# A change to a kernel

A Trainium2 kernel in raw Bass. Each change is traced through the code before it is run; then its result is given, and at the end why.

## The inputs

From the reference program:

~~~python
D_MODEL = 1024
BATCH = 1
SEQ = 512
DEPTH = 1
DEC_BATCH = 8
DEC_SEQ = 1
PAST_LEN = 4096
PAGE_SIZE = 128
PLE_DIM = 256
A_WIDTH = D_MODEL
A_GROUPS = 8
A_GROUP_DIM = A_WIDTH // A_GROUPS
A_CHUNK = 128
GLA_HEADS = 4
GLA_DK = D_MODEL // 2 // GLA_HEADS
GLA_DV = D_MODEL // GLA_HEADS
GLA_RANK = 16
GLA_TAU = 16.0
GLA_CHUNK = 16
PEER_HEADS = 8
PEER_NKEYS = 128
PEER_N = PEER_NKEYS * PEER_NKEYS
PEER_DKEY = 256
PEER_TOPK = 16
PEER_BLOCK = 128
DEEPNORM_ALPHA = (2.0 * DEPTH) ** 0.25
DEEPNORM_BETA = (8.0 * DEPTH) ** -0.25
LN_EPS = 1e-5
IN_SIZES = (A_WIDTH, A_WIDTH, GLA_HEADS * GLA_DK, GLA_HEADS * GLA_DK, GLA_HEADS * GLA_DV, GLA_HEADS * GLA_DV, GLA_RANK, D_MODEL, D_MODEL)
IN_COLS = sum(IN_SIZES)
kernel_name = 'hybrid_gmlp_gla_peer_decoder_step'
_drawn_inputs = setup_inputs
def setup_inputs(seed: int = 0) -> dict:
    key = jax.random.key(seed)
    ks = jax.random.split(key, 32)
    def nrm(k, shape, scale):
        return jax.random.normal(k, shape, jnp.float32) * scale
    return {
        'x_prompt': nrm(ks[0], (BATCH, SEQ, D_MODEL), 1.0),
        'x_sample': nrm(ks[1], (DEC_BATCH, DEC_SEQ, D_MODEL), 1.0),
        'state_gla': nrm(ks[2], (DEPTH, DEC_BATCH, GLA_HEADS, GLA_DK, GLA_DV), 0.5),
        'p_prompt': nrm(ks[3], (DEPTH, BATCH, SEQ, PLE_DIM), 1.0),
        'p_sample': nrm(ks[4], (DEPTH, DEC_BATCH, DEC_SEQ, PLE_DIM), 1.0),
        'w_in': nrm(ks[5], (DEPTH, D_MODEL, IN_COLS), D_MODEL ** -0.5),
        'w_s': nrm(ks[6], (DEPTH, A_GROUPS, A_CHUNK, A_CHUNK), A_CHUNK ** -0.5),
        'b_s': 1.0 + nrm(ks[7], (DEPTH, A_GROUPS, A_CHUNK), 0.1),
        'ln_v_g': 1.0 + nrm(ks[8], (DEPTH, A_WIDTH), 0.05),
        'ln_v_b': nrm(ks[9], (DEPTH, A_WIDTH), 0.02),
        'w_gk': nrm(ks[10], (DEPTH, GLA_RANK, GLA_HEADS * GLA_DK), GLA_RANK ** -0.5),
        'b_gk': nrm(ks[11], (DEPTH, GLA_HEADS * GLA_DK), 0.1),
        'gla_norm_g': 1.0 + nrm(ks[12], (DEPTH, GLA_DV), 0.05),
        'w_br_a': nrm(ks[13], (DEPTH, A_WIDTH, D_MODEL), A_WIDTH ** -0.5),
        'w_br_b': nrm(ks[14], (DEPTH, GLA_HEADS * GLA_DV, D_MODEL), (GLA_HEADS * GLA_DV) ** -0.5),
        'w_o': nrm(ks[15], (DEPTH, D_MODEL, D_MODEL), DEEPNORM_BETA * D_MODEL ** -0.5),
        'ln1_g': 1.0 + nrm(ks[16], (DEPTH, D_MODEL), 0.05),
        'ln1_b': nrm(ks[17], (DEPTH, D_MODEL), 0.02),
        'peer_wq': nrm(ks[18], (DEPTH, D_MODEL, PEER_HEADS * PEER_DKEY), D_MODEL ** -0.5),
        'peer_keys': nrm(ks[19], (DEPTH, PEER_HEADS, 2, PEER_NKEYS, PEER_DKEY // 2), (PEER_DKEY // 2) ** -0.5),
        'peer_u': nrm(ks[20], (DEPTH, PEER_N, D_MODEL), D_MODEL ** -0.5),
        'peer_v': nrm(ks[21], (DEPTH, PEER_N, D_MODEL), DEEPNORM_BETA),
        'ln2_g': 1.0 + nrm(ks[22], (DEPTH, D_MODEL), 0.05),
        'ln2_b': nrm(ks[23], (DEPTH, D_MODEL), 0.02),
        'w_pe': nrm(ks[24], (DEPTH, PLE_DIM, D_MODEL), PLE_DIM ** -0.5),
        'w_pg': nrm(ks[25], (DEPTH, D_MODEL, D_MODEL), D_MODEL ** -0.5),
    }
def setup_inputs(seed=0):
    import zlib
    import numpy as np
    out = dict(_drawn_inputs(seed))
    spreads = {}
    factors = {'ln_v_b': 2.857, 'ln2_b': 3.224}
    for name, (base, spread) in spreads.items():
        noise = np.random.default_rng([zlib.crc32(name.encode()), seed]).standard_normal(out[name].shape)
        drawn = base * np.exp(spread * noise) if base else spread * noise
        out[name] = __import__('jax').numpy.asarray(drawn.astype(out[name].dtype))
    for name, factor in factors.items():
        out[name] = (out[name] * factor).astype(out[name].dtype)
    return out
~~~

## The kernel

This version passes the check below. Parts that the changes do not touch are left out, as marked.

~~~python
import math
from contextlib import ExitStack
import concourse.bass as bass
from concourse import mybir
F32 = mybir.dt.float32
U32 = mybir.dt.uint32
ALU = mybir.AluOpType
ACT = mybir.ActivationFunctionType
AX = mybir.AxisListType
D = 1024
T, S = 512, 8
N = T + S
NT = T // 128
KC = D // 128
G = 8
H, DK, DV, RANK = 4, 128, 256, 16
PH, NK, TOPK = 8, 128, 16
# ... lines 18 to 29 left out
ROUTE_PARTS = 7
# ... lines 31 to 36 left out
SAMPLE_ROUTES_AT = 21
SAMPLE_DOTS_AT, SAMPLE_SUMS_AT = 26, 28
# ... lines 39 to 43 left out
def cols(j):
    return slice(128 * j, 128 * j + rows(j))
def local(j):
    return slice(128 * (j % 2), 128 * (j % 2) + 128) if j < NT else slice(256, CW)
# ... lines 48 to 51 left out
def weave(a, b):
    out, done = [], 0
    for i, e in enumerate(a):
        out.append(e)
# ... lines 56 to 59 left out
def mixers(g):
    j0, j1 = TILES[g][:2]
    q = columns(g, "q")
    out = [("job", g, "low", 0)] + q[:2] + [("job", g, "decay", h) for h in range(H)] + [("soft", g)] + q[2:]
# ... lines 64 to 85 left out
    vln = [("vln", j, part) for j in TILES[g] for part in range(2)]
    out += weave(ua, vln)
    out += weave(columns(g, "ga"), [("job", g, "z", half, j) for j in TILES[g] for half in range(2)])
# ... lines 89 to 92 left out
def queries(g):
    return [("job", g, "wq", i, j) for i in range(PH) for j in TILES[g]]
# ... lines 95 to 99 left out
def spread_over(events, first, last):
    table, total, run = {}, sum(cost(e) for e in events), 0.0
    start = first[0] * TOPK + first[1]
    n = last[0] * TOPK + last[1] - start + 1
    for e in events:
        at = start + min(int(run / total * n), n - 1)
        table.setdefault(divmod(at, TOPK), []).append(e)
        run += cost(e)
    return table
def turn(g, name, j):
# ... lines 110 to 137 stand in the diff
    wq2 = queries(1)
    behind = spread_over(wq[2:] + mixers(1) + second + wq2[:1], (-1, 0), (13, 6))
    behind.update(spread_over(wq2[1:], (13, 10), (15, 15)))
    for j, at in REST_AT.items():
        for k, e in enumerate(rest(j)):
            behind.setdefault((at, k + 2), []).append(e)
    choices = choices_at()
    for n in range(-1, ITERS + 1):
        for k in range(TOPK):
            if n == SAMPLE_DOTS_AT and k % 2 == 0:
# ... lines 148 to 157 stand in the diff
                out.append(("y", n // PH - 1))
            if n > 2 * PH and n % PH == 1 and k in (1, 3):
                out.append(("x2", n // PH - 1, k // 2))
            if n == X2_OF_FIRST and k in (9, 11):
                out.append(("x2", 0, k // 2 - 4))
            if n in range(ITERS) and k == 1:
                out.append(("weights", n))
                if n % 2:
                    out.append(("spread", n // 2))
            if n >= 1 and k % 4 == 3:
                out.append(("sums", n - 1, k - 3))
# ... lines 169 to 173 left out
        if n + 1 < ITERS:
            out.append(("gelu", n + 1))
    out += [("y", NT - 1)] + [("x2", NT - 1, part) for part in range(2)] + rest(NT - 1)
    return out
PLAN = plan()
JOB = {e: n for n, e in enumerate(e for e in PLAN if e[0] == "job")}
ON_DVE = ("kv", "ot", "outer", "brb", "z", "bra", "wo", "pe", "row", "ssum")
# ... lines 181 to 185 left out
def stream_of(g):
    order = [(name, 2 if name in ("q", "k") else 4) for name in ("q", "k", "v", "r", "gb", "brb", "va", "ua", "ga", "bra")]
    out = [(g, name, i) for name, n in order for i in ((2, 3, 0, 1) if name == "gb" else range(n))]
    out += [(g, "wo", i, half) for i in range(2) for half in range(2)]
    return out + [(g, "wq", i, half) for i in range(PH // 2) for half in range(2)]
# ... lines 191 to 196 left out
ROUTE = numbers(e[1:3] for e in PLAN if e[0] == "route" and e[3] == 0)
LN = numbers(e[:2] for e in PLAN if e[0] in ("vln", "x1", "x2") and e[2] == 0)
X2 = numbers(e[1] for e in PLAN if e[0] == "x2" and e[2] == 0)
REST = numbers(e[4] for e in PLAN if e[0] == "job" and e[2:4] == ("pe", 3))
PT_IN = {j: sum(16 if i == NT else 128 for i in list(REST)[:REST[j] + 1]) for j in REST}
U_SAMPLE, V_SAMPLE = (SAMPLE_DOTS_AT + 1) * TOPK, (SAMPLE_SUMS_AT - 1) * TOPK
def u_number(n, k):
    before = k // 2 + 1 if n == SAMPLE_DOTS_AT + 1 else S if n > SAMPLE_DOTS_AT else 0
# ... lines 205 to 207 left out
def v_number(n, k):
    before = 4 * (1 + k // 8) if n == SAMPLE_SUMS_AT - 1 else S if n >= SAMPLE_SUMS_AT else 0
# ... lines 210 to 212 left out
def places(first, total, more):
    free, out, uses, holder = list(range(first)), [], {}, {}
    for m in range(total):
        free = more.get(m, []) + free
        slot = free.pop(0)
        out.append((slot, uses.get(slot, 0), holder.get(slot)))
        uses[slot], holder[slot] = uses.get(slot, 0) + 1, m
        free.append(slot)
# ... lines 221 to 228 left out
def decoder_step(nc, x_all, x_t, state, p_t, w_blk, w_gkl, w_gk, b_gk, ws_t, ws0, b_s, lnv_g, lnv_b, gn_g,
                 w_o, ln1_g, ln1_b, w_q, keys_t, u_tab, v_tab, ln2_g, ln2_b, w_pe, w_pg,
                 y_all, st_p, st_s, cv_p, cv_s):
    with ExitStack() as ctx:
        def sem(name):
            return ctx.enter_context(nc.semaphore(name))
        def tensor(name, shape, dt=F32):
            return ctx.enter_context(nc.sbuf_tensor(name, shape, dt))
# ... lines 237 to 241 left out
        def at(off, *shape, dtype=F32):
# ... lines 243 to 257 left out
        keysT = take(2 * PH, NK)
# ... lines 259 to 274 left out
        scores = onehot.rearrange("p a b c -> p (a b c)")[:, 0:2 * NK].rearrange("p (a b) -> p a b", a=2)
        cand = onehot.rearrange("p a b c -> p (a b c)")[:, 2 * NK:2 * NK + TOPK * TOPK]
        qT = take(2, 128)
# ... lines 278 to 286 left out
        knatS = at(o_at + 1024, H, 128)[0:S]
        kpad = at(O_L, S, 128)[0:S]
        S0 = at(O_X1 + 2 * D, S, DV)
# ... lines 290 to 292 left out
        wpg = [at(O_RING, KC, 512), at(O_QK, KC, 512)]
        sg, pT = at(O_RING + 4096, D), at(O_RING + 5120, 2, 128)
        wpe = at(O_X, 2, D)
        x2T = at(O_L, KC, 128)
        idxS, gatesS = at(O_L + 1024, 2, TOPK, dtype=U32), at(O_L + 1056, 2, TOPK)
        idxT, gateT = at(O_L + 1088, PAIR, dtype=U32), at(O_L + 1120, PAIR)
        wpad = at(O_L + 1280, S, S)
        hS, aS = (at(O_L + 1344 + S * i, S) for i in range(2))
        qS = at(O_L + 1392, 2, 256)
        vbuf += [at(O_WS + D * i, D) for i in range(2)]
        ubuf.append(at(O_WS + 2 * D, D))
        vbuf += ubuf
        hS2 = at(O_L + 1376, 2, S)
        def values(j):
            return x1[:, 2 + j % 2, :] if j < NT else x1[:, NT, :]
        def q_of(j, h):
            return Q[j % 2][:, h, :] if j < NT else qS[:, h, :]
        ident = tensor("ident", [128, 128])
# ... lines 311 to 318 left out
        top, ex, iota16 = (tensor(n, [128, TOPK]) for n in ("top", "ex", "iota16"))
# ... lines 320 to 322 left out
        bnR, mvR = tensor("bnR", [128, 2, 6]), tensor("mvR", [128, 2, 2])
        sdR, rsR = tensor("sdR", [128, 2]), tensor("rsR", [128, 2])
# ... lines 325 to 327 left out
        soft = tensor("soft", [128, 3])
# ... lines 329 to 337 left out
        R = ctx.enter_context(nc.psum_tensor("R", [128, 512], F32))
        XD = ctx.enter_context(nc.psum_tensor("XD", [128, 1024], F32))
        x_in = [sem(f"x_in{i}") for i in range(KC // 2)]
        x2_in, gl_in, small_in, row_in, ws_in = (sem(n) for n in ("x2_in", "gl_in", "small_in", "row_in", "ws_in"))
        blk_in = [sem(f"blk_in{i}") for i in range(RING)]
        lnv_in, ln1_in, ln2_in, keys_in = (sem(n) for n in ("lnv_in", "ln1_in", "ln2_in", "keys_in"))
        xr_in = [sem(f"xr_in{j}") for j in range(NT + 1)]
        wpg_in, wpe_in, pt_in = sem("wpg_in"), sem("wpe_in"), sem("pt_in")
        s0_in, s0_out = sem("s0_in"), sem("s0_out")
        const_ok, cst_v, pool_chain, act_chain, dve_chain = (sem(n) for n in (
            "const_ok", "cst_v", "pool_chain", "act_chain", "dve_chain"))
        pj_done, pj_act, pj_dve = sem("pj_done"), sem("pj_act"), sem("pj_dve")
        soft_part, mid_ok, fac_ok, ent_ok, e_ok, qk_ok = (sem(n) for n in (
            "soft_part", "mid_ok", "fac_ok", "ent_ok", "e_ok", "qk_ok"))
# ... lines 352 to 359 stand in the diff
            "u_used", "v_used", "h_ok", "g_ok", "w_ok", "wpv_ok", "ap_ok", "y_done", "y_read"))
        hs_ok, gs_ok, wpad_ok, ids_ok = (sem(n) for n in ("hs_ok", "gs_ok", "wpad_ok", "ids_ok"))
        x3_ok, cv_out, stp_out, y_out = (sem(n) for n in ("x3_ok", "cv_out", "stp_out", "y_out"))
        block = ctx.enter_context(nc.Block())
        @block.sync
        def _(sp):
# ... lines 366 to 388 left out
            for i in range(KC // 2):
                c = slice(2 * i, 2 * i + 2)
# ... lines 391 to 403 left out
            sp.dma_start(keysT, keys_t).then_inc(keys_in, 16)
            both = {}
            for s, b in enumerate(STREAM):
                both.setdefault(last_job(b), []).append(s)
            rest_order = list(REST)
            for e in PLAN:
                if e[0] == "job":
# ... lines 411 to 416 left out
                    if e == ("job", 1, "wq", PH - 1, NT):
# ... lines 418 to 474 left out
        def _(pool):
            pool.memset(ident[:, :], 0.0).then_inc(pool_chain, 1)
# ... lines 477 to 500 left out
            for n in range(-1, ITERS + 1):
                if n + 1 < ITERS:
                    pool.wait_ge(route_ok, ROUTE[divmod(n + 1, PH)] + 1)
                if n == SAMPLE_DOTS_AT:
                    pool.wait_ge(ids_ok, 2)
                if n >= 1:
                    pool.wait_ge(idxv_ok, (n - 1) // 2 + 1)
# ... lines 508 to 522 left out
        def _(act):
# ... lines 524 to 528 left out
            def evacuate(e):
# ... lines 530 to 533 left out
                if name == "low":
                    act.activation(gkl[:, 0:ng], src[0:RANK, 0:ng], ACT.Copy).then_inc(pj_act, 1)
                elif name == "decay":
                    act.activation(logT[:, i, 0:ng], src[:, 0:ng], ACT.Identity, bias=bgk[:, i:i + 1]).then_inc(pj_act, 1)
                elif name in ("q", "k"):
                    act.activation(qkT[:, (0 if name == "q" else H) + 2 * i + c, 0:ng], src[:, 0:ng], ACT.Copy,
                                   scale=DK ** -0.5 if name == "q" else 1.0).then_inc(pj_act, 1)
# ... lines 541 to 550 left out
                elif name == "v":
                    p = rows(c)
                    act.activation(values(c)[0:p, BC * i:BC * i + BC], src[0:p, 0:BC], ACT.Copy).then_inc(pj_act, 1)
# ... lines 554 to 558 left out
                elif name == "wq":
                    p = rows(c)
                    if c == NT:
                        act.wait_ge(x1_ok, NT + 1)
                        b = slice(i % 4 * 32, i % 4 * 32 + 32)
                        act.activation(qS[b, i // 4, :], src[b, 0:256], ACT.Copy).then_inc(pj_act, 1)
                        return
                    if g:
                        act.wait_ge(qt_done, ROUTE[c - 2, PH - 1] + 1)
                    act.activation(q_of(c, i), src[:, 0:256], ACT.Copy).then_inc(pj_act, 1)
                elif name == "att":
                    act.wait_ge(att_ok, 2 * c + i + 1)
                    act.activation(knat, src[:, 256:512].rearrange("p (a b) -> p a b", a=2), ACT.Copy).then_inc(pj_act, 1)
# ... lines 572 to 574 left out
                elif name == "sk":
                    act.activation(knatS, src[0:S, :].rearrange("p (a b) -> p a b", a=H), ACT.Copy).then_inc(pj_act, 1)
                elif name == "os":
                    head_outputs(NT, i, 1, S, src)
                elif name in ("t1", "t2"):
                    p = rows(c)
                    dst = x1T[:, 4 * i:4 * i + 4, local(c)] if name == "t1" else x2T[:, 4 * i:4 * i + 4, 0:p]
                    act.activation(dst, src.rearrange("p (a b) -> p a b", a=4)[:, :, 0:p], ACT.Copy).then_inc(pj_act, 1)
# ... lines 583 to 586 left out
            def soft_logs(g):
# ... lines 588 to 590 left out
                link(act.activation(tmp, tmp, ACT.Exp, scale=-1.0))
                act.activation(tmp, tmp, ACT.Ln, bias=1.0).then_inc(soft_part, 1)
            def decays(j):
                g = group(j)
                if j == TILES[g][0]:
                    act.wait_ge(mid_ok, g + 1)
                    f = slice(2 * g, 2 * g + 2 + g)
                    act.activation(fac[:, f, :], fac[:, f, :], ACT.Exp, scale=1.0 / TAU).then_inc(fac_ok, 1)
                if j == NT:
                    act.activation(egT[:, :, :], logT[:, :, 256:CW], ACT.Exp, scale=1.0 / TAU).then_inc(e_ok, 1)
# ... lines 601 to 603 left out
                for h in range(H):
                    act.activation(Ep[:, h, :], logT[:, h, local(j)], ACT.Exp, scale=1.0 / TAU,
                                   bias=mid[:, j, 0, h:h + 1])
                    last = act.activation(Em[:, h, :], logT[:, h, local(j)], ACT.Exp, scale=-1.0 / TAU,
                                          bias=mid[:, j, 1, h:h + 1])
                last.then_inc(e_ok, 1)
            def head_outputs(j, first, n, p, src):
                for i in range(n):
                    last = act.activation(oN[j % 2][0:p, first + i, :], src[0:p, i * DV:(i + 1) * DV], ACT.Square,
                                          accum_out=ss[0:p, j % 2, first + i:first + i + 1])
                link(last)
# ... lines 615 to 632 stand in the diff
                    act.wait_ge(v_used, v_number(2 * m - 3, TOPK - 1) + 1)
                act.wait_ge(ap_ok, 2)
                for j in range(4):
                    b = slice(32 * j, 32 * j + 32)
                    dst = wpadV[m % 2].rearrange("p a b -> p (a b)").rearrange("p (c x) -> p c x", c=4)
                    last = act.activation(dst[b, :, 8 * j:8 * j + 33 * 7 + 1:33],
                                          wT[b, m % 2, :].rearrange("p (c i) -> p c i", c=4), ACT.Copy)
                last.then_inc(wpv_ok, 1)
            act.wait_ge(small_in, 32)
            for e in PLAN:
                what, args = e[0], e[1:]
                if what == "job":
                    if e in ACT_DONE:
                        evacuate(e)
                elif what == "soft":
                    soft_logs(*args)
                elif what == "decays":
                    decays(*args)
                elif what == "rms":
                    j = args[0]
                    p = rows(j)
                    act.wait_ge(ms_ok, j + 1)
                    act.activation(sdO[0:p, :], ss[0:p, j % 2, :], ACT.Sqrt).then_inc(sdo_ok, 1)
                elif what in ("vln", "x1", "x2") and args[1] == 0:
                    p, i = rows(args[0]), int(what == "x2")
                    act.wait_ge(var_ok, LN[what, args[0]] + 1)
# ... lines 659 to 664 stand in the diff
                    act.activation(hact[:, n % 2, :], hraw[:, n % 2, :], ACT.Gelu_apprx_tanh).then_inc(g_ok, 1)
                elif what == "spread":
                    spread(*args)
                elif what == "sample dot" and args[0] == S - 1:
                    act.wait_ge(hs_ok, 1)
                    act.activation(aS, hS, ACT.Gelu_apprx_tanh).then_inc(gs_ok, 1)
        @block.vector
        def _(v):
# ... lines 673 to 682 left out
            v.tensor_scalar(aP.rearrange("p (c j i) -> p c j i", c=4, j=4),
                            ident[:, :].rearrange("p (j c i) -> p c j i", c=4, j=4), ALPHA, None, ALU.mult).then_inc(ap_ok, 1)
            def constants():
                v.wait_ge(ws_in, 16)
                v.wait_ge(row_in, 48)
                v.tensor_tensor(wsT, wsT, mask.unsqueeze(1).broadcast_to([128, G, 128]), ALU.mult).then_inc(cst_v, 1)
                v.tensor_copy(bs0[:, :, :], bsrow.rearrange("p (a b) -> p a b", a=G)[:, :, 0:1].broadcast_to(
                    [1, G, S])).then_inc(cst_v, 1)
                v.tensor_tensor(dg[:, :, :], ident[0:S, 0:S].unsqueeze(1).broadcast_to([S, G, S]),
                                w00[:, :].unsqueeze(2).broadcast_to([S, G, S]), ALU.mult).then_inc(cst_v, 1)
            def scan(g):
                v.wait_ge(soft_part, g + 1)
                ng = NG[g]
                link(v.scalar_tensor_tensor(out=logT[:, :, 0:ng], in0=logT[:, :, 0:ng], scalar=0.0, in1=rT[:, 0:H, 0:ng],
                                            op0=ALU.min, op1=ALU.subtract))
                for j in TILES[g][:2]:
                    for h in range(H):
                        c = logT[:, h, local(j)]
                        count(v.tensor_tensor_scan(c, ones, c, 0.0, ALU.mult, ALU.add))
# ... lines 702 to 705 left out
                for j in (j0, j1):
                    m = column(128 * (j % 2) + 63)
                    count(v.tensor_scalar(mid[:, j, 0, :], m, -1.0 / TAU, None, ALU.mult))
                    count(v.tensor_scalar(mid[:, j, 1, :], m, 1.0 / TAU, None, ALU.mult))
                if g:
                    count(v.tensor_copy(fac[:, NT, :], column(63)))
                count(v.tensor_tensor(fac[:, j1, :], column(255), column(191), ALU.subtract))
                link(v.tensor_tensor(fac[:, j0, :], column(127), column(63), ALU.subtract))
                link(v.tensor_tensor(fac[:, j0, :], fac[:, j0, :], column(191), ALU.add))
                v.sem_inc(mid_ok, 1)
            def decayed(j):
# ... lines 717 to 719 left out
                if j == TILES[1][0]:
                    v.wait_ge(fac_ok, 2)
                    for h in range(H):
                        count(v.tensor_scalar(Sst[:, h, :], Sst[:, h, :], fac[:, NT, h:h + 1], None, ALU.mult))
# ... lines 724 to 727 left out
                count(v.tensor_tensor(qkT[:, 0:H, local(j)], qkT[:, 0:H, local(j)], Ep, ALU.mult))
                link(v.tensor_tensor(qkT[:, H:2 * H, local(j)], qkT[:, H:2 * H, local(j)], Em, ALU.mult))
                v.sem_inc(qk_ok, 1)
            def output_norm(j):
                p = rows(j)
                v.wait_ge(pj_act, ACT_DONE["job", group(j), "o", 1, j] if j < NT else ACT_DONE["job", 1, "os", H - 1, NT])
                v.tensor_scalar(ss[0:p, j % 2, :], ss[0:p, j % 2, :], 1.0 / DV, EPS, ALU.mult, ALU.add).then_inc(ms_ok, 1)
                v.wait_ge(sdo_ok, j + 1)
                link(v.reciprocal(ss[0:p, j % 2, :], sdO[0:p, :]))
                v.tensor_tensor(oN[j % 2][0:p], oN[j % 2][0:p], ss[0:p, j % 2, :].unsqueeze(2).broadcast_to([p, H, DV]),
                                ALU.mult).then_inc(on_ok, 1)
            def sample_head(h):
# ... lines 740 to 743 left out
                v.tensor_tensor(kpad, knatS[:, h, :].unsqueeze(1).broadcast_to([S, S, 128]),
                                ident[0:S, 0:S].unsqueeze(2).broadcast_to([S, S, 128]), ALU.mult).then_inc(kpad_ok, 1)
                v.tensor_copy(qpad[:, :, :].rearrange("p a b -> p (a b)")[:, 0:S * S:S + 1],
                              qkT[:, h, 256:CW]).then_inc(kpad_ok, 1)
            def layernorm(what, j, part):
                p, i = rows(j), int(what == "x2")
                t = values(j)[0:p] if what == "vln" else x1[0:p, j, :]
                if part == 0:
# ... lines 752 to 755 left out
                    elif j == NT:
                        v.wait_ge(pj_dve, DVE_DONE["job", 1, "ssum", 1, 1])
# ... lines 758 to 768 left out
                v.wait_ge(sd_ok, LN[what, j] + 1)
# ... lines 770 to 775 left out
            def combine(e):
# ... lines 777 to 821 left out
                if name == "z":
# ... lines 823 to 825 left out
                    v.tensor_tensor(t, t, src[:, 0:4 * p].rearrange("p (a b) -> p a b", a=4), ALU.mult).then_inc(pj_dve, 1)
                    return
                if name == "row":
# ... lines 829 to 832 left out
                    v.tensor_tensor_reduce(out=t, in0=t, in1=src, scale=1.0, scalar=0.0, op0=ALU.mult, op1=ALU.add,
                                           accum_out=hS2[:, c, i:i + 1]).then_inc(pj_dve, 1)
# ... lines 835 to 840 left out
                if name == "ssum":
                    t = x1[0:S, NT, 512 * i:512 * i + 512]
                    if c:
                        v.wait_ge(pj_dve, DVE_DONE["job", 1, "ssum", i, 0])
                    v.scalar_tensor_tensor(out=t, in0=t, scalar=1.0 if c else ALPHA, in1=src[0:S, :], op0=ALU.mult,
                                           op1=ALU.add).then_inc(pj_dve, 1)
                    return
                if name == "brb":
                    v.wait_ge(pj_act, ACT_DONE["job", g, "gb", i, c])
                    t = gbT[:, 2 * i + c, 0:NG[g]]
                    v.tensor_tensor(t, t, src[:, 0:NG[g]], ALU.mult).then_inc(pj_dve, 1)
                elif name == "bra":
                    v.wait_ge(pj_act, ACT_DONE["job", g, "ga", i, c])
                    t, b = gaT[:, 2 * i + c, 0:NG[g]], gbT[:, 2 * i + c, 0:NG[g]]
                    v.tensor_tensor(t, t, src[:, 0:NG[g]], ALU.mult).then_inc(pj_dve, 1)
                    v.wait_ge(pj_dve, n)
                    v.tensor_tensor(t, t, b, ALU.add).then_inc(m_ok, 1)
                elif name == "wo":
# ... lines 859 to 861 left out
                    v.scalar_tensor_tensor(out=t, in0=t, scalar=ALPHA, in1=src[0:p, 0:256], op0=ALU.mult,
                                           op1=ALU.add).then_inc(pj_dve, 1)
                else:
# ... lines 865 to 867 left out
                    v.tensor_tensor(s, s, src[0:p, 0:256], ALU.mult).then_inc(pj_dve, 1)
# ... lines 869 to 876 left out
            def route(j, h, part):
                p, r, q = 128, ROUTE[j, h], q_of(j, h)
                if part == 0:
                    last = h if j < NT else 4 * h + 3
                    v.wait_ge(pj_act, ACT_DONE["job", group(j), "wq", last, j])
                    count(v.bn_stats(bnR[0:p, 0, :], q[0:p, 0:128]))
                    link(v.bn_stats(bnR[0:p, 1, :], q[0:p, 128:256]))
                    count(v.bn_aggr(mvR[0:p, 0, :], bnR[0:p, 0, :]))
                    link(v.bn_aggr(mvR[0:p, 1, :], bnR[0:p, 1, :]))
                    v.tensor_scalar(mvR[0:p, :, 1:2], mvR[0:p, :, 1:2], EPS, None, ALU.add).then_inc(varr_ok, 1)
# ... lines 887 to 899 stand in the diff
                    top16(vals[0:p, 1, :], inds[0:p, 1, :], scores[0:p, 1, :])
                    v.tensor_copy(indf[0:p], inds[0:p])
                elif part == 4:
                    link(v.tensor_tensor(cand[0:p].rearrange("p (a b) -> p a b", a=TOPK),
                                         vals[0:p, 0, :].unsqueeze(2).broadcast_to([p, TOPK, TOPK]),
                                         vals[0:p, 1, :].unsqueeze(1).broadcast_to([p, TOPK, TOPK]), ALU.add))
                    top16(top[0:p], topi[0:p], cand[0:p])
                    link(v.tensor_scalar(soft[0:p, 0:1], top[0:p, 0:1], -1.0, None, ALU.mult))
                    v.sem_inc(exp_in, 1)
                elif part == 5:
# ... lines 910 to 915 left out
                    link(v.tensor_tensor(onehot[0:p], onehot[0:p],
                                         indf[0:p].unsqueeze(2).broadcast_to([p, 2, TOPK, TOPK]), ALU.mult))
                    link(v.tensor_reduce(e12[0:p], onehot[0:p], AX.X, ALU.add))
                else:
                    v.wait_ge(exp_ok, r + 1)
                    link(v.reciprocal(soft[0:p, 2:3], soft[0:p, 1:2]))
                    m = (j * PH + h) % AHEAD
                    gate_out, idx_out = (gates[:, m, :], idx[:, m, :]) if j < NT else (gatesS[:, h, :], idxS[:, h, :])
                    v.tensor_scalar(gate_out[0:p], ex[0:p, :], soft[0:p, 2:3], None, ALU.mult)
                    link(v.scalar_tensor_tensor(out=idx_out[0:p], in0=e12[0:p, 0, :], scalar=float(NK),
                                                in1=e12[0:p, 1, :], op0=ALU.mult, op1=ALU.add))
                    v.sem_inc(route_ok, 1)
                    if j < NT and h % 2:
                        pair = (j * PH + h) // 2
                        if pair >= 4:
                            v.wait_ge(v_used, v_number(2 * (pair - 4) + 1, TOPK - 1) + 1)
                        v.transpose(idxV[pair % 4][:, :], idx[:, m - 1:m + 1, :].rearrange("p a b -> p (a b)")).then_inc(
                            idxv_ok, 1)
            def dot(n, k):
                m = u_number(n, k)
                if n % PH == 0 and k == 0:
                    v.wait_ge(x1_ok, n // PH + 1)
                    link(v.tensor_copy(XD[:, :], x1[:, n // PH, :]))
# ... lines 939 to 941 left out
                v.tensor_tensor_reduce(out=t, in0=t, in1=XD[:, :], scale=1.0, scalar=0.0, op0=ALU.mult,
                                       op1=ALU.add, accum_out=hraw[:, n % 2, k:k + 1]).then_inc(u_used, 1)
# ... lines 944 to 946 left out
            def weights(n):
                m, part = n // 2, slice(n % 2 * TOPK, n % 2 * TOPK + TOPK)
                v.wait_ge(g_ok, n + 1)
                link(v.tensor_tensor(wgt[:, m % 2, part], hact[:, n % 2, :], gates[:, n % AHEAD, :], ALU.mult))
# ... lines 951 to 954 left out
            for e in PLAN:
                what, args = e[0], e[1:]
                if what == "job":
                    if e in DVE_DONE and e[2] != "row":
                        combine(e)
                    if e[2] == "att":
                        v.wait_ge(pj_done, JOB[e] + 1)
                        v.tensor_tensor(attS, PJ[:, JOB[e] % BANKS, 0:256].rearrange("p (a b) -> p a b", a=2),
                                        mask.unsqueeze(1).broadcast_to([128, 2, 128]), ALU.mult).then_inc(att_ok, 1)
                elif what == "scan":
# ... lines 965 to 992 left out
                elif what == "sample weights":
                    v.wait_ge(gs_ok, 1)
                    v.wait_ge(ids_ok, 2)
                    v.tensor_tensor(wpad.rearrange("p a b -> p (a b)")[:, 0:S * S:S + 1], aS, gateT[:, FIRST:32],
                                    ALU.mult).then_inc(wpad_ok, 1)
        @block.tensor
        def _(pe):
            mm = nc.tensor.matmul
# ... lines 1001 to 1004 left out
            def job(e):
# ... lines 1006 to 1078 left out
                elif name == "kv":
                    pe.wait_ge(pj_act, ACT_DONE["job", g, "att", i, c])
                    for a in range(2):
                        h = 2 * i + a
                        last = mm(out[:, a * DV:(a + 1) * DV], knat[:, a, :], values(c)[:, h * DV:(h + 1) * DV], start=True,
                                  stop=True)
                elif name == "ot":
                    p = rows(c)
                    pe.wait_ge(on_ok, c + 1)
                    for a in range(4):
                        k = 4 * i + a
                        last = nc.tensor.transpose(out[:, a * 128:a * 128 + p],
                                                   oN[c % 2][0:p, k // 2, k % 2 * 128:k % 2 * 128 + 128], ident[0:p, 0:p])
                elif name == "sk":
                    for h in range(H):
                        last = nc.tensor.transpose(out[0:S, h * 128:(h + 1) * 128], qkT[:, H + h, 256:CW], ident[:, :])
                elif name == "outer":
                    pe.wait_ge(kpad_ok, 2 * i + 1)
                    for b in (2 * c, 2 * c + 1):
                        last = mm(out[:, b % 2 * DV:(b % 2 + 1) * DV], kpad[:, b, :], values(NT)[0:S, i * DV:(i + 1) * DV],
                                  start=True, stop=True)
                elif name == "os":
                    pe.wait_ge(kpad_ok, 2 * i + 2)
                    pe.wait_ge(s0_new, S * (i + 1))
                    for b in range(S):
                        last = mm(out[0:S, 0:DV], qpad[:, b, :], S0[:, b, :], start=b == 0, stop=b == S - 1)
                elif name == "z":
# ... lines 1106 to 1108 left out
                    for a in range(4):
# ... lines 1110 to 1112 left out
                        mm(out[:, a * p:(a + 1) * p], values(c)[0:p, k * 128:(k + 1) * 128], w, start=True, stop=False)
                        last = mm(out[:, a * p:(a + 1) * p], ones[0:1, :], b, start=False, stop=True)
                elif name in ("t1", "t2"):
# ... lines 1116 to 1120 left out
                    for a in range(4):
                        k = 4 * i + a
                        last = nc.tensor.transpose(out[:, a * 128:a * 128 + p], x1[0:p, c, k * 128:(k + 1) * 128],
                                                   ident[0:p, 0:p])
                elif name == "row":
                    pe.wait_ge(x1_ok, NT + 1)
                    last = mm(out, ident[0:S, i:i + 1].broadcast_to([S, 128]), x1[0:S, NT, 512 * c:512 * c + 512], start=True,
                              stop=True)
                elif name == "ssum":
                    pe.wait_ge(wpad_ok, 1)
                    for b in range(4 * c, 4 * c + 4):
# ... lines 1132 to 1134 left out
                        last = mm(out[0:S, :], wpad[:, b, :], vbuf[slot][:, 512 * i:512 * i + 512], start=b % 4 == 0,
                                  stop=b % 4 == 3)
                else:
# ... lines 1138 to 1141 left out
                        pe.wait_ge(pj_dve, DVE_DONE["job", g, "ot", 1, TILES[g][-1]])
                    w = ring[block_of(g, name, i)]
                    for k in range(KC):
                        last = mm(out[:, 0:ng], w[:, k, 128 * c:128 * c + 128], src[:, k, 0:ng], start=k == 0,
                                  stop=k == KC - 1)
                last.then_inc(pj_done, 1)
# ... lines 1148 to 1174 stand in the diff
                if first:
                    if j:
                        pe.wait_ge(y_read, j)
                    pe.wait_ge(ap_ok, 2)
                    for s in range(2):
                        mm(Y[:, s, :], aP, x1[:, j, 512 * s:512 * s + 512], start=True, stop=False)
                if d % PAIR == 0:
# ... lines 1182 to 1186 left out
                for s in range(2):
                    for i, slot in enumerate(four):
                        g = tokens_of((d + i) % PAIR)
                        c = g // 8
                        last = mm(Y[32 * c:32 * c + 32, s, :], wpadV[d // PAIR % 2][:, g, :],
                                  vbuf[slot][:, 512 * s:512 * s + 512], start=False, stop=final)
                        if s == 1:
                            last.then_inc(v_used, 1)
                if final:
                    pe.wait_ge(v_used, v_number(n, k + 3) + 1)
                    pe.sem_inc(y_done, 1)
            pe.wait_ge(const_ok, 5)
            for e in PLAN:
# ... lines 1200 to 1207 stand in the diff
    import numpy as np
    import concourse.bacc as bacc
    from concourse.bass_utils import run_bass_kernel_spmd
    a = {k: np.asarray(t) for k, t in inputs.items()}
    def chunked(w, width):
        r, c = w.shape
# ... lines 1214 to 1218 left out
    for name in BLOCKS:
# ... lines 1220 to 1226 left out
        blocks.append(chunked(src[:, c:c + BC], BC)[0])
    x_all = np.concatenate([a["x_prompt"][0], a["x_sample"][:, 0]])
    p_all = np.concatenate([a["p_prompt"][0, 0], a["p_sample"][0, :, 0]])
    ins = {
# ... lines 1231 to 1246 left out
        "keys_t": a["peer_keys"][0].reshape(2 * PH, NK, 128).transpose(2, 0, 1),
# ... lines 1248 to 1255 left out
    for name, t in ins.items():
        arrays[f"in_{name}"] = np.ascontiguousarray(t)
        aps.append(nc.dram_tensor(f"in_{name}", t.shape, F32, kind="ExternalInput").ap())
    for name, shape in outs.items():
        aps.append(nc.dram_tensor(f"out_{name}", shape, F32, kind="ExternalOutput").ap())
# ... lines 1261 to 1267 left out
~~~

## The check

Each version is built for the chip and then run in the instruction-level simulator with its race detector on. The run must end, and the outputs must be finite and agree with the reference within bounds. A version can fail by a data race, a semaphore race, a deadlock, NaN or inf, wrong values, a read of memory that it has not written, or a refusal by the build. The simulator fills memory that was never written with NaN and refuses most reads of bytes that still belong to an earlier tile. The race detector takes semaphore waits and drains, with what follows from them, as order. Queue order serves between TensorE's matmuls and transposes, except in the row-tile case below; on another engine it does not order a compute instruction's write after an earlier compute instruction's read, whatever the distance. It also counts as data races, when nothing orders them, two engines on one PSUM bank and 32-partition quadrant, reads included; two matmuls from different row tiles of one tiling mode into one bank and quadrant; and two Pool instructions in which different Q7 cores both read or both write the same 16 partitions, the cores being counted from each operand's start partition. A wait on an engine's compute instruction covers its earlier compute instructions. Most reads of SBUF or PSUM bytes last written under another tensor's name are refused, padding included.

## Change 1, to the kernel above

~~~diff
--- before.py
+++ after.py
@@ -110,28 +110,30 @@
     return [("job", g, name, half, j) for half in range(2)]
 def rest(j):
     return turn(1, "t2", j) + [("job", 1, w, s, j) for s in range(4) for w in ("pg", "pe")]
+def choice(j, h):
+    parts = [("route", j, h, part) for part in range(ROUTE_PARTS)]
+    return parts[:2] + [("q turn", j, h), ("scores", j, h)] + parts[2:]
 def choices_at():
     table = {}
+    def put(events, step, slots):
+        for e, k in zip(events, slots):
+            table.setdefault(divmod(TOPK * step + k, TOPK), []).append(e)
     for r in range(1, ITERS):
-        packed = r - 3 in range(SAMPLE_ROUTES_AT - 1, SAMPLE_ROUTES_AT + 2)
-        for part in range(ROUTE_PARTS):
-            if r == 1:
-                at = TOPK * (r - 2) + part
-            elif packed:
-                at = TOPK * (r - 3) + PH + part
-            else:
-                at = TOPK * (r - 3) + PH + 2 * part
-            table.setdefault(divmod(at, TOPK), []).append(("route", *divmod(r, PH), part))
+        if r == 1:
+            put(choice(0, 1), -1, (1, 2, 2, 3, 4, 5, 6, 7, 8))
+        elif r - 3 in range(SAMPLE_ROUTES_AT - 1, SAMPLE_ROUTES_AT + 2):
+            put(choice(*divmod(r, PH)), r - 3, (8, 9, 10, 11, 12, 13, 14, 15, 15))
+        else:
+            put(choice(*divmod(r, PH)), r - 3, (5, 7, 8, 10, 12, 14, 16, 18, 20))
     for half in range(2):
-        for part in range(ROUTE_PARTS):
-            table[SAMPLE_ROUTES_AT + half, part] = [("route", NT, half, part)]
-    table[SAMPLE_ROUTES_AT + 1, ROUTE_PARTS] = [("samples",)]
+        put(choice(NT, half), SAMPLE_ROUTES_AT + half, (0, 1, 2, 3, 4, 5, 6, 7, 7))
+    put([("samples",)], SAMPLE_ROUTES_AT + 1, (7,))
     return table
 def plan():
     x1 = [[("x1", j, part) for part in range(2)] for j in range(NT + 1)]
     wo, wq = out_rows(0), queries(0)
     out = mixers(0) + wo[:7] + x1[0][:1] + wo[7:] + x1[0][1:] + turn(0, "t1", 0) + wq[:1]
-    out += [("route", 0, 0, part) for part in range(ROUTE_PARTS)]
+    out += choice(0, 0)
     out += x1[1] + turn(0, "t1", 1) + wq[1:2]
     second = out_rows(1) + [e for j in TILES[1] for e in x1[j]]
     second += [e for j in TILES[1] for e in turn(1, "t1", j)]
@@ -148,10 +150,10 @@
                 out.append(("sample dot", k // 2))
             if n == SAMPLE_SUMS_AT and k == 0:
                 out.append(("sample weights",))
-            if n == SAMPLE_SUMS_AT and k in (3, 11):
-                out += [("job", 1, "ssum", s, k // 8) for s in range(2)]
-            if n == SAMPLE_SUMS_AT and k in (13, 15):
-                out.append(("x2", NT, k // 2 - 6))
+            if n == SAMPLE_SUMS_AT and k in (4, 6, 12, 14):
+                out.append(("job", 1, "ssum", k % 8 // 2 - 2, k // 8))
+            if n == SAMPLE_SUMS_AT + 1 and k in (5, 7):
+                out.append(("x2", NT, k // 2 - 2))
             if n + 1 < ITERS:
                 out.append(("dots", n + 1, k))
             if n > PH and n % PH == 1 and k == 1:
@@ -352,8 +354,8 @@
         att_ok, s_ok, ms_ok, sdo_ok, on_ok, kpad_ok, s0_new = (sem(n) for n in (
             "att_ok", "s_ok", "ms_ok", "sdo_ok", "on_ok", "kpad_ok", "s0_new"))
         var_ok, sd_ok, vn_ok, m_ok, x1_ok, x2_ok = (sem(n) for n in ("var_ok", "sd_ok", "vn_ok", "m_ok", "x1_ok", "x2_ok"))
-        varr_ok, sdr_ok, qn_ok, qt_done, qt_ok, s_done, sc_ok, exp_in, exp_ok, route_ok, idxv_ok = (sem(n) for n in (
-            "varr_ok", "sdr_ok", "qn_ok", "qt_done", "qt_ok", "s_done", "sc_ok", "exp_in", "exp_ok", "route_ok", "idxv_ok"))
+        varr_ok, sdr_ok, nmr_ok, qn_ok, qt_done, qt_ok, s_done, sc_ok, exp_in, exp_ok, route_ok, idxv_ok = (sem(n) for n in (
+            "varr_ok", "sdr_ok", "nmr_ok", "qn_ok", "qt_done", "qt_ok", "s_done", "sc_ok", "exp_in", "exp_ok", "route_ok", "idxv_ok"))
         u_in = [sem(f"u_in{i}") for i in range(len(ubuf))]
         v_in = [sem(f"v_in{i}") for i in range(len(vbuf))]
         u_used, v_used, h_ok, g_ok, w_ok, wpv_ok, ap_ok, y_done, y_read = (sem(n) for n in (
@@ -615,18 +617,30 @@
                 act.activation(oN[j % 2][0:p, first:first + n, :], src[0:p, 0:n * DV].rearrange("p (a b) -> p a b", a=n),
                                ACT.Copy).then_inc(pj_act, 1)
             def route(j, h, part):
-                p, r = 128, ROUTE[j, h]
-                if part == 1:
+                r, q = ROUTE[j, h], q_of(j, h)
+                if part == 0:
                     act.wait_ge(varr_ok, r + 1)
-                    act.activation(sdR[0:p, :], mvR[0:p, :, 1:2].rearrange("p a b -> p (a b)"), ACT.Sqrt).then_inc(sdr_ok, 1)
-                elif part == 2:
-                    act.wait_ge(qt_done, r + 1)
-                    act.activation(qT[:, :, 0:p], R[:, 0:256].rearrange("p (a b) -> p a b", a=2)[:, :, 0:p],
-                                   ACT.Copy).then_inc(qt_ok, 1)
+                    act.activation(sdR[:, :], mvR[:, :, 1:2].rearrange("p a b -> p (a b)"), ACT.Sqrt).then_inc(sdr_ok, 1)
+                elif part == 1:
+                    act.wait_ge(nmr_ok, r + 1)
+                    for i in range(2):
+                        half = q[:, 128 * i:128 * i + 128]
+                        act.activation(half, half, ACT.Identity, scale=rsR[:, i:i + 1],
+                                       bias=mvR[:, i, 0:1]).then_inc(qn_ok, 1)
                 elif part == 5:
                     act.wait_ge(exp_in, r + 1)
-                    act.activation(ex[0:p, :], top[0:p, :], ACT.Exp, bias=soft[0:p, 0:1],
-                                   accum_out=soft[0:p, 1:2]).then_inc(exp_ok, 1)
+                    act.activation(ex[:, :], top[:, :], ACT.Exp, bias=soft[:, 0:1],
+                                   accum_out=soft[:, 1:2]).then_inc(exp_ok, 1)
+            def turned(j, h):
+                r = ROUTE[j, h]
+                act.wait_ge(qt_done, r + 1)
+                act.activation(qT, R[:, 0:256].rearrange("p (a b) -> p a b", a=2), ACT.Copy).then_inc(qt_ok, 1)
+            def take_scores(j, h):
+                r = ROUTE[j, h]
+                act.wait_ge(s_done, r + 1)
+                if r:
+                    act.wait_ge(route_ok, r)
+                act.activation(scores, R[:, 256:512].rearrange("p (a b) -> p a b", a=2), ACT.Copy).then_inc(sc_ok, 1)
             def spread(m):
                 act.wait_ge(w_ok, m + 1)
                 if m >= 2:
@@ -659,6 +673,10 @@
                     act.activation(sd[i][0:p, :], mv[i][0:p, 1:2], ACT.Sqrt).then_inc(sd_ok, 1)
                 elif what == "route":
                     route(*args)
+                elif what == "q turn":
+                    turned(*args)
+                elif what == "scores":
+                    take_scores(*args)
                 elif what == "gelu":
                     n = args[0]
                     act.wait_ge(h_ok, n + 1)
@@ -887,13 +905,10 @@
                 elif part == 1:
                     v.wait_ge(sdr_ok, r + 1)
                     link(v.reciprocal(rsR[0:p, :], sdR[0:p, :]))
-                    for i in range(2):
-                        half = q[0:p, 128 * i:128 * i + 128]
-                        v.tensor_scalar(half, half, mvR[0:p, i, 0:1], rsR[0:p, i:i + 1], ALU.subtract,
-                                        ALU.mult).then_inc(qn_ok, 1)
+                    mean = mvR[:, :, 0:1].rearrange("p a b -> p (a b)")
+                    v.scalar_tensor_tensor(out=mean, in0=mean, scalar=-1.0, in1=rsR[:, :], op0=ALU.mult,
+                                           op1=ALU.mult).then_inc(nmr_ok, 1)
                 elif part == 2:
-                    v.wait_ge(s_done, r + 1)
-                    v.tensor_copy(scores[0:p], R[0:p, 256:512].rearrange("p (a b) -> p a b", a=2)).then_inc(sc_ok, 1)
                     v.wait_ge(sc_ok, r + 1)
                     top16(vals[0:p, 0, :], inds[0:p, 0, :], scores[0:p, 0, :])
                 elif part == 3:
@@ -1148,27 +1163,27 @@
                 if name == "ssum" and i:
                     pe.wait_ge(pj_done, n + 1)
                     pe.sem_inc(v_used, 4)
-            def route(j, h, part):
-                p, r, q = 128, ROUTE[j, h], q_of(j, h)
-                if part == 1:
-                    pe.wait_ge(qn_ok, 2 * r + 2)
-                    if r:
-                        pe.wait_ge(sc_ok, r)
-                    for i in range(2):
-                        last = nc.tensor.transpose(R[:, i * 128:i * 128 + p], q[0:p, 128 * i:128 * i + 128], ident[0:p, 0:p])
-                    last.then_inc(qt_done, 1)
-                elif part == 2:
-                    pe.wait_ge(qt_ok, r + 1)
-                    pe.wait_ge(keys_in, 16)
-                    for i in range(2):
-                        out = R[:, 256 + i * 128:384 + i * 128]
-                        if j < NT:
-                            last = mm(out, qT[:, i, :], keysT[:, 2 * h + i, :], start=True, stop=True)
-                            continue
-                        for a in range(4):
-                            b = slice(32 * a, 32 * a + 32)
-                            last = mm(out[b], qT[:, i, b], keysT[:, 2 * (4 * h + a) + i, :], start=True, stop=True)
-                    last.then_inc(s_done, 1)
+            def turn_queries(j, h):
+                r, q = ROUTE[j, h], q_of(j, h)
+                pe.wait_ge(qn_ok, 2 * r + 2)
+                if r:
+                    pe.wait_ge(sc_ok, r)
+                for i in range(2):
+                    last = nc.tensor.transpose(R[:, i * 128:i * 128 + 128], q[:, 128 * i:128 * i + 128], ident[:, :])
+                last.then_inc(qt_done, 1)
+            def make_scores(j, h):
+                r = ROUTE[j, h]
+                pe.wait_ge(qt_ok, r + 1)
+                pe.wait_ge(keys_in, 16)
+                for i in range(2):
+                    out = R[:, 256 + i * 128:384 + i * 128]
+                    if j < NT:
+                        last = mm(out, qT[:, i, :], keysT[:, 2 * h + i, :], start=True, stop=True)
+                        continue
+                    for a in range(4):
+                        b = slice(32 * a, 32 * a + 32)
+                        last = mm(out[b], qT[:, i, b], keysT[:, 2 * (4 * h + a) + i, :], start=True, stop=True)
+                last.then_inc(s_done, 1)
             def sums(n, k):
                 d = n * TOPK + k
                 j, first, final = n // PH, d % SLOTS == 0, d % SLOTS == SLOTS - 4
@@ -1200,8 +1215,10 @@
                 what, args = e[0], e[1:]
                 if what == "job":
                     job(e)
-                elif what == "route":
-                    route(*args)
+                elif what == "q turn":
+                    turn_queries(*args)
+                elif what == "scores":
+                    make_scores(*args)
                 elif what == "sums":
                     sums(*args)
 def kernel(**inputs):
~~~

### Trace

1. The diff, hunk by hunk.
   - Plan: `choice` gives nine events per route (seven parts, `q turn`, `scores`). `choices_at` moves their slots, and the first route uses `choice(0, 0)`.
   - Plan: the `ssum` jobs move from k 3 and 11 to k 4, 6, 12, 14 of step 28. `x2` of NT moves from step 28 to step 29, k 5 and 7.
   - Semaphores: `nmr_ok` is new.
   - ACT: it scales q in place (`rsR`, `mvR`, `qn_ok`), copies R to `qT`, and copies R 256:512 to `scores` (`sc_ok`).
   - Vector: part 1 makes -mean*rs in `mvR`; the `scores` copy is removed.
   - PE: `route` is split into `turn_queries` and `make_scores`; dispatch follows.

2. Normalisation. Vector links the reciprocal, then `scalar_tensor_tensor(out=mean, in0=mean, scalar=-1.0, in1=rsR)` increments `nmr_ok`. ACT waits for r+1 and computes q*rs + (-mean*rs), which equals (q-mean)*rs. The Trainium skill's page "ScalarE: Activation LUTs" gives ACTIVATE as func(scale*in+bias), with per-partition pointers allowed. `bn_stats` reads of q end before `varr_ok` through links. Each activation increments `qn_ok`, two per route, and PE waits for 2r+2. The values and counts agree.

3. Can the next route's part 0 overwrite `mvR` under ACT? Vector part 2 of route r waits for `sc_ok` r+1. That increment comes from ACT after both Identity reads, and a wait covers earlier ACT instructions. Next, where does route r+1 part 0 stand against part 2?
   - r=1: slots 1, 2, 2, 3, 4, 5, 6, 7, 8 of step -1; part 2 is at 4.
   - r=2: part 0 at slot 5, part 1 at 7, `q turn` at 8, `scores` at 10. The routes interleave, but part 0 follows part 2 of r=1.
   - r=3 starts at absolute slot 5, while r=2 ends at -16+20=4.
   - r=22 ends at step 20 slot 4; r=23 runs 8..15; sample half 0 runs 0..7 of step 21; r=24 runs 8..15; r=26 starts at step 23 slot 5.
   - r=31 ends at step 29 slot 4.
   No part 0 precedes the previous part 2, so `mvR` is safe.

4. `scores` lies on `onehot`. ACT waits for `route_ok` r before its copy. `route_ok` r is incremented after linked index arithmetic, itself after the linked `onehot` reduction of route r-1. For r=2, part 6 of r=1 is at slot 8 and `scores` at 10, so the increment stands earlier in the plan and no cycle arises.

5. R and `qT`. PE's transposes wait for `sc_ok` r, hence ACT's read of the previous scores. `make_scores` waits for `qt_ok`, hence ACT's read of R 0:256. ACT's next `qT` write follows its own wait on the previous `s_done`. PE and ACT therefore take turns on the bank, with a semaphore at each handover.

6. Does route 2 now start before its queries exist? It needs `wq` (2, tile 0), the third event of `behind`, spread over 231 slots. `cost` is left out. Group 1 has roughly a hundred jobs of that size; at equal cost the third event falls by slot 4, before slot 5. The printed lines show no cycle here.

7. The `ssum` move. Arguments: k=4 gives (0,0), k=6 (1,0), k=12 (0,1), k=14 (1,1). The job order is unchanged. Their position relative to `sums` is not. At step 28 `sums` are emitted at k 3, 7, 11, 15 as (27,0), (27,4), (27,8), (27,12). Before, `ssum` c=0 at k=3 was appended ahead of `sums` at k=3, and c=1 at k=11 likewise. Now `sums` (27,0) comes before `ssum` c=0, and (27,8) before c=1.

8. Does anything count on that order? `before = 4 * (1 + k // 8) if n == SAMPLE_SUMS_AT - 1` is unchanged, with `V_SAMPLE = 27*16 = 432`. So the V loads are numbered as follows:
   - 432..435: samples 0..3
   - 436..443: (27,0..7)
   - 444..447: samples 4..7
   - 448..455: (27,8..15)
   The consumption counter `v_used` is read by number: the printed waits use `v_number(...) + 1`, and `places` records each slot's previous holder number.

9. PE's increments in the new order. On reaching step 28 k=3, `v_used` is 432. `sums(27,0)` increments it once for each of four rows: 433..436. Only at k=6 does `if name == "ssum" and i: ... pe.sem_inc(v_used, 4)` make it 440. Thus a value of 433..436, which by numbering frees the sample slots 432..435, is reached from the reads of 436..439. `ssum` has not yet read `vbuf[slot]` for samples 0..3. The second group repeats this: `sums(27,8)` takes the counter 444 to 448, which releases 444..447 before k=12 and 14 read them.

10. Is the early release closed elsewhere? The Pool lines that issue V gathers (508 to 522) are left out, so the exact wait text is not visible. The holder numbers of `places` and the printed uses of `v_used` make it holder+1. Pool is also paced by `u_used`: a U slot wait proves a dot some ring length behind. Vector passes the `ssum` combine only at k=4 and 6, before dots (29,4) and (29,6), so a U wait on an older dot does not include the `ssum` reads. PE queue order puts `ssum` after the increments that free the slot, so it gives Pool nothing. A gather can then write a sample row's slot while `ssum` matmuls read it, with no ordering edge.

11. Could this be a hang or semaphore race instead? PE is the only incrementer, the total returns to 440 and 452 after each group, and `sums(27,0)` needs rows gathered after the samples into other slots. Later waits, such as ACT's for m=15 on (27,15), see the full count. Neither appears.

12. `x2` of NT at step 29: it follows the last `ssum` and its wait on `DVE_DONE[... "ssum", 1, 1]`. `LN` and `X2` are rebuilt from the plan. `REST_AT` is left out, so whether its `t2` turn stands before slot 5 cannot be read.

13. Weighing. The route rewrite closes at each handover. The `ssum` order now disagrees with the numbering of `v_used`, so the slots of eight sample rows are released before they are read. The forecast is a data race between a V gather and the `ssum` matmuls; wrong sample values would be the later symptom.

Verdict before the run: it fails with a data race (chance of passing: 17 in 100).

### Result

The version deadlocked.

~~~text
DeadlockException: Deadlock detected!
simulate(): machine quiescent with 18 timeline(s) still parked — deadlock:
  core 0 I-13689: parked on SemWait { wait: SyncWait { sync_type: semaphore, id: 156, ant_name: Some("qn_ok"), wait_mode: sem_ge_imm, wait_value: Some(34), wait_reg: None }, receive_overhead_ns: 12 }
  core 0 I-2229: parked on SemWait { wait: SyncWait { sync_type: semaphore, id: 191, ant_name: Some("u_used"), wait_mode: sem_ge_imm, wait_value: Some(231), wait_reg: None }, receive_overhead_ns: 8 }
  core 0 I-363: parked on SemWait { wait: SyncWait { sync_type: semaphore, id: 131, ant_name: Some("pj_done"), wait_mode: sem_ge_imm, wait_value: Some(279), wait_reg: None }, receive_overhead_ns: 0 }
  core 0 I-5421: parked on SemWait { wait: SyncWait { sync_type: semaphore, id: 153, ant_name: Some("varr_ok"), wait_mode: sem_ge_imm, wait_value: Some(17), wait_reg: None }, receive_overhead_ns: 8 }
  core 0 I-8252: parked on SemWait { wait: SyncWait { sync_type: semaphore, id: 132, ant_name: Some("pj_act"), wait_mode: sem_ge_imm, wait_value: Some(178), wait_reg: None }, receive_overhead_ns: 7 }
[cut]
~~~

## Trying a fix

The message (cut after five entries) shows PE parked on `qn_ok` 34, which is 2r+2 for r=16, and ACT on `varr_ok` 17, which is r+1 for r=16. The wait for `pj_act` 178 is most likely Vector's, in part 0 of route (2,0), for the `wq` evacuation. That job is `wq2[:1]`, the last event spread up to (13, 6). The slots `(5, 7, 8, ...)` put route 16 at (13, 5), so ACT must pass the route before it evacuates the job. Part 0 stood at slot 8 before. A repair can end the spread before slot 5; moving its end to (13, 4) keeps the new slots. The same slip of order is the one steps 8 and 9 found: `ssum` must precede `sums` (27,0) and (27,8), as `v_number` assumes. Slots 1, 3, 9 and 11 supply that and keep the spacing.

~~~diff
--- before.py
+++ after.py
@@ -139,5 +139,5 @@
     second += [e for j in TILES[1] for e in turn(1, "t1", j)]
     wq2 = queries(1)
-    behind = spread_over(wq[2:] + mixers(1) + second + wq2[:1], (-1, 0), (13, 6))
+    behind = spread_over(wq[2:] + mixers(1) + second + wq2[:1], (-1, 0), (13, 4))
     behind.update(spread_over(wq2[1:], (13, 10), (15, 15)))
     for j, at in REST_AT.items():
@@ -151,6 +151,6 @@
             if n == SAMPLE_SUMS_AT and k == 0:
                 out.append(("sample weights",))
-            if n == SAMPLE_SUMS_AT and k in (4, 6, 12, 14):
-                out.append(("job", 1, "ssum", k % 8 // 2 - 2, k // 8))
+            if n == SAMPLE_SUMS_AT and k in (1, 3, 9, 11):
+                out.append(("job", 1, "ssum", k % 8 // 2, k // 8))
             if n == SAMPLE_SUMS_AT + 1 and k in (5, 7):
                 out.append(("x2", NT, k // 2 - 2))
~~~

The spread now covers 229 slots, so its last event stands at (13, 4) at the latest, before route 16. Routes 17 and 18 find their `wq` jobs at about (13, 13) and (14, 2) if costs are equal. The `ssum` pairs come before the `sums` of slots 3 and 11, so `v_used` follows its numbering. The main risk left is `x2` of NT at step 29 against the left-out `REST_AT`; the shift of the other spread events by up to two slots weighs less. Chance of passing: 77 in 100.

The patched version passed the check.

The run confirms that no deadlock remains and, as step 12 left open, that `x2` of NT can stand at step 29. The patched version was not run on a chip. The first hunk cures the cycle: the query job now precedes its route. It moves the spread events up to two slots earlier. Starting route 16 at slot 7 would serve as well. The `ssum` hunk gives up slots 4, 6, 12 and 14. No run tested either hunk alone.

## Why change 1 failed

The rule comes from the code: each engine but Pool walks PLAN in order, so no wait may stand on an engine ahead of an event of that same engine on which the awaited increment depends. Here ACT waits for `varr_ok` in part 0, Vector gives it only after `pj_act`, and ACT's evacuation of the query stands later. The diff had also moved ACT's wait for `varr_ok` from part 1 to part 0; in part 1, at slot 7, it would still have stood after the job. The old formula gave part 0 of this route slot `PH`, 8, past the last slot allowed for the query's job, and that protected these lines before the change. A chip would hang too: the ScalarE and VectorE queues are strict FIFO by the Trainium skill's page "PSUM — Partial Sum Buffer", and the semaphore waits are in the program.

The trace in hindsight. Step 6 asked the right question, whether a query exists before its route, but only for route 2: "The printed lines show no cycle here." Step 3 checked `mvR` at several routes and never reached 16, where the group changes. It was assumed that the first route under the new slots was the critical one. The bound `(13, 6)` beside slot 5 of step `r - 3` = 13 showed the danger. The exact slot depends on `cost`, which is left out, so that the job stood behind part 0 is inferred from the parked waits; the old start cleared the bound for any cost. The "roughly a hundred jobs" of step 6 was an estimate.

Step 11 limited the deadlock question to `v_used`, so its "Neither appears" was wrong for the hang. Step 13's "The route rewrite closes at each handover" was false too: the handover of the query from the `wq` job to route 16 does not close.

Steps 7 to 10 describe an early release of sample slots at step 28. No run reached it in that form, since the deadlock comes at step 13, so the race that step 13 forecast is neither confirmed nor refuted. The patched version restores the order that `v_number` assumes.

To carry over. When events in a static plan shared by in-order engines move earlier, or a wait moves into an earlier event, compare each moved wait with the latest slot that its producer may take, above all where the producer changes group, as at `r == 2 * PH`.
